# A change to a kernel

A Trainium2 kernel in raw Bass. Each change is traced through the code before it is run; then its result is given, and at the end why.

## The inputs

From the reference program:

~~~python
D_MODEL = 1024
BATCH = 1
SEQ = 256
DEPTH = 2
N_MEM = 256
EPS = 1e-6
A_WIDTH = D_MODEL // 2
A_CONV = 3
B_HEADS = 8
B_HEAD_DIM = D_MODEL // (2 * B_HEADS)
DILATED_PATTERN = ((128, 1), (512, 4), (2048, 16))
C_HEADS = 8
C_HEAD_DIM = D_MODEL // C_HEADS
C_CONV = 4
C_CHUNK = 64
X_HEADS = 4
X_HEAD_DIM = 64
D_FF = 2816
N_EXPERTS = 8
TOP_K = 2
D_FF_EXPERT = D_FF // 2
N_EVEN = (DEPTH + 1) // 2
N_ODD = DEPTH // 2
N_META = 16
BLOCK = 128
D_INNER = 2 * D_MODEL
SSD_HEAD_DIM = 64
SSD_HEADS = D_INNER // SSD_HEAD_DIM
SSD_GROUPS = 8
SSD_HEADS_PER_GROUP = SSD_HEADS // SSD_GROUPS
SSD_STATE = 128
CONV_WIDTH = 4
CONV_DIM = D_INNER + 2 * SSD_GROUPS * SSD_STATE
ATTN_HEAD_DIM = 64
ATTN_Q_HEADS = D_MODEL // ATTN_HEAD_DIM
ATTN_KV_HEADS = ATTN_Q_HEADS // 4
ATTN_REP = ATTN_Q_HEADS // ATTN_KV_HEADS
D_ATTN = ATTN_Q_HEADS * ATTN_HEAD_DIM
D_KV = ATTN_KV_HEADS * ATTN_HEAD_DIM
WINDOW = 128
ROPE_THETA = 10000.0
N_BRANCH = 2
D_FF_2 = 4 * D_MODEL
def setup_inputs(seed=0):
    out = dict(first_inputs(seed))
    for name, value in second_inputs(seed + 1).items():
        if name != "x":
            out[name + "_2"] = value
    return out
def setup_inputs(seed=0):
    import zlib
    import numpy as np
    out = dict(_drawn_inputs(seed))
    spreads = {}
    factors = {'norm_xattn': 8.0,
     'ev_k_norm': 2.894,
     'xa_q_norm': 2.935,
     'norm1_g_2': 3.955,
     'b_gate_2': 8.0,
     'conv_b_2': 8.0,
     'd_skip_2': 64.0,
     'ssd_norm_g_2': 5.996,
     'q_norm_g_2': 8.0,
     'k_norm_g_2': 8.0,
     'sinks_2': 26.243,
     'norm2_g_2': 2.953}
    for name, (base, spread) in spreads.items():
        noise = np.random.default_rng([zlib.crc32(name.encode()), seed]).standard_normal(out[name].shape)
        drawn = base * np.exp(spread * noise) if base else spread * noise
        out[name] = jnp.asarray(drawn.astype(out[name].dtype))
    for name, factor in factors.items():
        out[name] = (out[name] * factor).astype(out[name].dtype)
    return out
~~~

## The kernel

This version passes the check below. Parts that the changes do not touch are left out, as marked.

~~~python
from contextlib import ExitStack
import numpy as np
import concourse.bass as bass
from concourse import mybir
F32 = mybir.dt.float32
F32R = mybir.dt.float32r
U32 = mybir.dt.uint32
ALU = mybir.AluOpType
ACT = mybir.ActivationFunctionType
AX_X = mybir.AxisListType.X
P = 128
D = 1024
# ... lines 13 to 24 left out
DELTA_LEVELS = 7
# ... lines 26 to 28 left out
SSD_HEADS, SSD_GROUPS, SSD_R, SSD_P = 32, 8, 4, 64
# ... lines 30 to 68 left out
def plan_stream():
    plan, order = {}, []
    for name, kind, size in STREAM:
# ... lines 72 to 93 left out
        plan[name] = segs
# ... lines 95 to 98 left out
    for seg in order:
# ... lines 100 to 102 left out
        seg.unit_base, seg.part_base, seg.slot_base = units_before, parts_before, slots_before
# ... lines 104 to 133 left out
    for seg, after in zip(order, order[1:] + [None]):
        seg.after = after
# ... lines 136 to 138 left out
    return plan, order, slots_before
def split_segment(seg, n):
    a = Segment(seg.name, n, seg.slots, seg.units, seg.unit0)
    b = Segment(seg.name, seg.iters - n, seg.slots, seg.units, 0)
    for s, done in ((a, 0), (b, n)):
# ... lines 144 to 147 left out
        s.unit_base = seg.unit_base + done * len(seg.units)
        s.part_base = seg.part_base + done * seg.parts
        s.slot_base = seg.slot_base + done * len(seg.slots)
    a.after, b.after = b, seg.after
# ... lines 152 to 167 left out
    at, out = 0, {}
# ... lines 169 to 174 left out
        self.sem, self.base = sem, 0
    def at(self, n):
        return self.base + n
# ... lines 178 to 181 left out
        self.sem, self.count = sem, 0
# ... lines 183 to 186 left out
class Program:
    def __init__(self, nc, ctx, block, upto):
        self.nc, self.ctx, self.block, self.upto = nc, ctx, block, upto
        self.counts = {}
        self.plan, self.order, self.n_slots = plan_stream()
        end = self.order[-1]
        if end.iters > 1:
            self.plan[end.name] = self.order[-1:] = list(split_segment(end, end.iters - 1))
            self.plan[end.name][1].unit0 = (end.iters - 1) * len(end.units)
# ... lines 196 to 200 left out
        self.unit_free = self.sem("unit_free")
# ... lines 202 to 224 left out
        self.ps = ctx.enter_context(nc.psum_tensor("ps", [P, 8, 512], F32))
    def sem(self, name):
        return self.ctx.enter_context(self.nc.semaphore(name))
    def counted(self, name):
        if name not in self.counts:
            self.counts[name] = Counted(self.sem(name))
        return self.counts[name]
    def par(self, name, first=0, n=1):
        at = self.par_at[name][0] + first
# ... lines 234 to 237 left out
        at, size = self.con_at[name]
# ... lines 239 to 256 left out
    def stage_end(self):
        self.stages += 1
        goal = 3 * self.stages
        for start in (self.block.tensor, self.block.scalar, self.block.vector):
            @start
            def _(eng):
                eng.drain().then_inc(self.stage_done, 1)
                eng.wait_ge(self.stage_done, goal)
# ... lines 265 to 270 left out
def at_dyn(view, first, n, size=None):
    return view[:, first:first + n] if isinstance(first, int) else view[:, bass.ds(first, n)]
# ... lines 273 to 296 left out
def gemm(p, name, xs, T, act_unit=None, dve_unit=None, signals=(), pair=lambda j: j % 2, before=None,
         act_late=None):
    for seg in p.plan[name]:
        nu = len(seg.units)
        @p.block.tensor
        def _(pe):
            def body(i):
                for j, unit in enumerate(seg.units):
                    number = seg.unit_base + j + 1
                    if number > 2:
                        pe.wait_ge(p.unit_free, i * nu + (number - 2))
                    used = sorted({c[0] for chunk in unit for c in chunk})
                    for s in used:
# ... lines 310 to 313 left out
                        for w, parts in ((p.w_high, (0, 1)), (p.w_low, (0,))):
                            if w is p.w_low and s in seg.first_used[j]:
                                pe.wait_ge(p.split, number)
                            for c, chunk in enumerate(unit):
                                for n, (slot, k, col, xk, which) in enumerate(chunk):
                                    if slot != s:
                                        continue
                                    for x in parts:
                                        if before is not None and w is p.w_high and x == 0:
                                            before(pe, i, j, n)
                                        mm = pe.matmul(p.ps[:, 2 * pair(j) + c, 0:T], w[:, b, col:col + P], xs[which][x][:, xk, 0:T],
# ... lines 325 to 328 left out
        for unit_fn, split_fn, start in ((act_unit, round_slot, p.block.scalar), (dve_unit, rest_slot, p.block.vector)):
            @start
            def _(eng):
                def body(i):
                    for j, unit in enumerate(seg.units):
# ... lines 334 to 340 left out
                        if unit_fn is not None:
                            eng.wait_ge(p.part_done, i * seg.parts + (seg.part_base + seg.part_end[j]))
                            unit_fn(eng, i, i * nu + (seg.unit0 + j), j, p.ps[:, 2 * pair(j):2 * pair(j) + len(unit), 0:T])
# ... lines 344 to 350 left out
    for name, n in signals:
        p.counted(name).close(n)
def take_copy(p, dst, T, per=2, func=ACT.Copy):
    def unit(act, i, u, j, bank):
        act.activation(at_dyn(dst, per * u, per)[:, :, 0:T], bank, func).then_inc(p.unit_free, 1)
    return unit
def take_add(p, dst, T, per):
    def unit(dve, i, u, j, bank):
        out = at_dyn(dst, per * u, per)[:, :, 0:T]
        dve.tensor_tensor(out, bank, out, ALU.add).then_inc(p.unit_free, 1)
    return unit
def split_activations(p, src, n, T, dst=None):
    high, low = dst or (p.high[:, 0:n, 0:T], p.low[:, 0:n, 0:T])
    done = p.counted("high_ready")
    @p.block.scalar
    def _(act):
        for k in range(0, n, 4):
            m = min(4, n - k)
            act.activation(high[:, k:k + m], src[:, k:k + m], ACT.Copy).then_inc(done.sem, 1)
    @p.block.vector
    def _(dve):
        for c, k in enumerate(range(0, n, 4)):
            m = min(4, n - k)
            dve.wait_ge(done.sem, done.at(c + 1))
            dve.tensor_tensor(low[:, k:k + m], src[:, k:k + m], high[:, k:k + m].bitcast(F32), ALU.subtract)
    done.close(-(-n // 4))
    p.stage_end()
    return [(high, low)]
def norm(p, src, gain, gain0, T):
    sq = p.u[:, :, 0:T]
    half = KD // 2
    squares, sums, means, roots = (p.counted(n) for n in ("squares_ready", "sums_ready", "means_ready", "roots_ready"))
    normed, high = p.counted("normed"), p.counted("high_ready")
    @p.block.scalar
    def _(act):
        act.activation(sq[:, 0:half], src[:, 0:half, 0:T], ACT.Square).then_inc(squares.sem, 1)
        act.wait_ge(means.sem, means.at(1))
        act.activation(p.rstd[:, 0:T], p.rstd[:, 0:T], ACT.Sqrt).then_inc(roots.sem, 1)
        for c in range(2):
            act.wait_ge(normed.sem, normed.at(c + 1))
            act.activation(p.high[:, c * half:(c + 1) * half, 0:T], p.u[:, c * half:(c + 1) * half, 0:T], ACT.Copy).then_inc(high.sem, 1)
    @p.block.tensor
    def _(pe):
        pe.wait_ge(squares.sem, squares.at(2))
        for k in range(KD):
            mm = pe.matmul(p.ps[:, 7, 0:T], p.con("ones"), sq[:, k], start=(k == 0), stop=(k == KD - 1))
        mm.then_inc(sums.sem, 1)
    @p.block.vector
    def _(dve):
        dve.tensor_tensor(sq[:, half:], src[:, half:KD, 0:T], src[:, half:KD, 0:T], ALU.mult).then_inc(squares.sem, 1)
        dve.wait_ge(sums.sem, sums.at(1))
        dve.tensor_scalar(p.rstd[:, 0:T], p.ps[:, 7, 0:T], 1.0 / D, EPS, ALU.mult, ALU.add).then_inc(means.sem, 1)
        dve.wait_ge(roots.sem, roots.at(1))
        p.dve_steps.link(dve, dve.reciprocal(p.rstd[:, 0:T], p.rstd[:, 0:T]))
        for k in range(KD):
            ins = dve.scalar_tensor_tensor(p.u[:, k, 0:T], src[:, k, 0:T], p.par(gain, gain0 + k), p.rstd[:, 0:T], ALU.mult, ALU.mult)
            if k % half == half - 1:
                ins.then_inc(normed.sem, 1)
        for c in range(2):
            dve.wait_ge(high.sem, high.at(c + 1))
            ks = slice(c * half, (c + 1) * half)
            dve.tensor_tensor(p.low[:, ks, 0:T], p.u[:, ks, 0:T], p.high[:, ks, 0:T].bitcast(F32), ALU.subtract)
    for s, n in ((squares, 2), (sums, 1), (means, 1), (roots, 1), (normed, 2), (high, 2)):
        s.close(n)
    p.stage_end()
    return [(p.high, p.low)]
def head_norm(p, x, gains, T, heads, scale, eps, group=1):
# ... lines 418 to 422 left out
    squares, sums, means, roots, inverse, spread, scaled = (p.counted(s) for s in (
# ... lines 424 to 427 left out
    def _(act):
        for b, (c, m) in enumerate(pieces):
            if b >= 2:
                act.wait_ge(sums.sem, sums.at(b - 1))
            act.activation(sq[:, 4 * (b % 2):4 * (b % 2) + m], x[:, c:c + m], ACT.Square).then_inc(squares.sem, 1)
        act.wait_ge(means.sem, means.at(1))
        act.activation(rstd, rstd, ACT.Sqrt).then_inc(roots.sem, 1)
# ... lines 435 to 452 left out
    def _(dve):
        dve.wait_ge(sums.sem, sums.at(len(pieces)))
        dve.tensor_scalar(rstd, p.ps[0:rows, 7, 0:T], scale, eps, ALU.mult, ALU.add).then_inc(means.sem, 1)
        if heads == 2:
            dve.tensor_copy(picks.rearrange("r (c m) -> r c m", m=P // 2), p.con("ident", n=rows, rows=rows)[:, :, None].to_broadcast([rows, rows, P // 2]))
        dve.wait_ge(roots.sem, roots.at(1))
        dve.reciprocal(rstd, rstd).then_inc(inverse.sem, 1)
        for g in range(ng):
            dve.wait_ge(spread.sem, spread.at(g + 1))
            for c in range(g * group, (g + 1) * group):
                ins = dve.scalar_tensor_tensor(x[:, c], x[:, c], gains[c], p.ps[:, g % 7, 0:T], ALU.mult, ALU.mult)
            ins.then_inc(scaled.sem, 1)
    for s, k in ((squares, len(pieces)), (sums, len(pieces)), (means, 1), (roots, 1), (inverse, 1), (spread, ng), (scaled, ng)):
        s.close(k)
    p.stage_end()
def to_tokens(p, src, n_chunks, tiles, dst, T):
    groups = [(i, o, n, c, min(4, n_chunks - c)) for i, (o, n) in enumerate(tiles) for c in range(0, n_chunks, 4)]
    turned, moved = p.counted("turned"), p.counted("moved")
    @p.block.tensor
    def _(pe):
        for g, (i, o, n, c0, m) in enumerate(groups):
            if g >= 4:
                pe.wait_ge(moved.sem, moved.at(g - 3))
            for c in range(m):
                mm = pe.transpose(p.ps[0:n, 4 + g % 4, c * P:(c + 1) * P], src[:, c0 + c, o:o + n], p.con("ident"))
            mm.then_inc(turned.sem, 1)
    @p.block.scalar
    def _(act):
        for g, (i, o, n, c0, m) in enumerate(groups):
            act.wait_ge(turned.sem, turned.at(g + 1))
            act.activation(dst[0:n, i, c0 * P:(c0 + m) * P], p.ps[0:n, 4 + g % 4, 0:m * P], ACT.Copy).then_inc(moved.sem, 1)
    turned.close(len(groups))
    moved.close(len(groups))
    p.stage_end()
def from_tokens(p, src, dst, tiles):
    groups = [(i, o, n, c) for i, (o, n) in enumerate(tiles) for c in (0, 4)]
    turned, moved = p.counted("turned"), p.counted("moved")
    @p.block.tensor
    def _(pe):
        pe.wait_ge(p.loaded, p.n_loads)
        for g, (i, o, n, c0) in enumerate(groups):
            if g >= 4:
                pe.wait_ge(moved.sem, moved.at(g - 3))
            for c in range(4):
                mm = pe.transpose(p.ps[:, 4 + g % 4, c * P:c * P + n], src[0:n, i, (c0 + c) * P:(c0 + c + 1) * P],
                                  p.con("ident", n=n, rows=n))
            mm.then_inc(turned.sem, 1)
    @p.block.scalar
    def _(act):
        for g, (i, o, n, c0) in enumerate(groups):
            act.wait_ge(turned.sem, turned.at(g + 1))
            bank = p.ps[:, 4 + g % 4, :].rearrange("p (c t) -> p c t", t=P)
            act.activation(dst[:, c0:c0 + 4, o:o + n], bank[:, :, 0:n], ACT.Copy).then_inc(moved.sem, 1)
    turned.close(len(groups))
    moved.close(len(groups))
    p.stage_end()
def attention(p, items, scale, at):
    masked, at = p.area(at, 3, L2)
    probs, at = p.area(at, 4, L2)
    turned_p, at = p.area(at, 3, 3, P)
    small, at = p.area(at, 4, 8)
    names = ("scores_ready", "masked_ready", "exp_ready", "probs_ready", "probs_turned", "turned_ready", "heads_ready", "heads_moved")
    scores, mask_ok, exp_ok, prob_ok, turn_ok, tcopy_ok, head_ok, moved = (p.counted(n) for n in names)
# ... lines 516 to 579 left out
    def _(act):
# ... lines 581 to 591 left out
        def do_copy(i):
# ... lines 593 to 596 left out
            bank = p.ps[:, 3 + i % 3, 0:3 * P].rearrange("p (n t) -> p n t", t=P)
# ... lines 598 to 604 left out
            for r, (n, m, rows) in enumerate(runs):
                ins = act.activation(turned_p[0:rows, i % 3, n:m, 0:t["nq"]], bank[0:rows, n:m, 0:t["nq"]], ACT.Copy)
# ... lines 607 to 621 left out
    p.stage_end()
# ... lines 623 to 634 left out
def layer_even(p):
    T = SEQ
    proj, at = p.area(p.a0, 24, T)
    padded, at = p.area(at, 4, T + A_CONV - 1)
    cat, at = p.area(at, 8, T)
    v_tok, at = p.area(at, 2, 512)
    x = norm(p, p.h, "norm_mix", 0, T)
    gemm(p, "ev_in", x, T, act_unit=take_copy(p, proj, T))
    p.stage_end()
    gb, gc, xc, q, k, v = (proj[:, 4 * i:4 * i + 4] for i in range(6))
    @p.block.vector
    def _(dve):
        dve.memset(padded[:, :, 0:A_CONV - 1], 0.0)
        p.dve_steps.link(dve, dve.tensor_tensor(padded[:, :, A_CONV - 1:], gc, xc, ALU.mult))
        for c in range(4):
            w = lambda j: p.par("ev_conv", j * 4 + c)
            p.dve_steps.link(dve, dve.tensor_scalar(cat[:, c], padded[:, c, 0:T], w(0), None, ALU.mult))
            for j in range(1, A_CONV):
                p.dve_steps.link(dve, dve.scalar_tensor_tensor(cat[:, c], padded[:, c, j:j + T], w(j), cat[:, c], ALU.mult, ALU.add))
        dve.tensor_tensor(cat[:, 0:4], cat[:, 0:4], gb, ALU.mult)
# ... lines 655 to 658 left out
    gemm(p, "ev_out", x, T, dve_unit=take_add(p, p.h, T, 2))
    p.stage_end()
def memory_heads(p, layer):
    T = SEQ
    kv, at = p.area(p.a0, 4, T)
    x = norm(p, p.mem, "norm_mem", KD * layer, T)
    gemm(p, f"xa_kv{layer}", x, T, act_unit=take_copy(p, kv, T))
    p.stage_end()
    k = p.mem_k[:, 2 * layer:2 * layer + 2]
    @p.block.scalar
    def _(act):
        p.act_steps.link(act, act.activation(k, kv[:, 0:2], ACT.Copy))
    head_norm(p, k, [p.par("xa_k_norm", layer)] * 2, T, 2, 1.0 / 64, EPS)
    to_tokens(p, kv[:, 2:4], 2, TILES1, p.mem_v[:, 2 * layer:2 * layer + 2], T)
def cross_attention(p, layer):
    T = SEQ
    q, at = p.area(p.a0, 2, T)
    o, at = p.area(at, 2, T)
    x = norm(p, p.h, "norm_xattn", KD * layer, T)
    gemm(p, f"xa_q{layer}", x, T, act_unit=take_copy(p, q, T))
    p.stage_end()
# ... lines 680 to 684 left out
    gemm(p, f"xa_o{layer}", x, T, dve_unit=take_add(p, p.h, T, 2))
    p.stage_end()
def gated_hidden(p, hidden, silu, prod, kt, weight=None):
    T = SEQ
    gated, product, high = p.counted("gate_ready"), p.counted("product_ready"), p.counted("high_ready")
    up = p.counted("up_ready")
    def act_unit(act, i, u, j, bank):
        if j >= kt:
            return
        act.activation(silu[:, j % 2], bank[:, 0], ACT.Silu).then_inc(gated.sem, 1)
        act.wait_ge(product.sem, u + product.at(1))
        act.activation(chunk(0, u, j), prod[:, j % 2], ACT.Copy).then_inc(high.sem, 1)
    def chunk(part, u, j):
        return (at_dyn(hidden[part], u, 1) if weight is None else hidden[part][:, j:j + 1])[:, 0]
    def dve_unit(dve, i, u, j, bank):
        top = bank[:, 1]
        if weight is not None:
            dve.tensor_tensor(prod[:, j % 2], top, at_dyn(weight, i, 1)[:, 0], ALU.mult).then_inc(up.sem, 1)
# ... lines 703 to 707 left out
        dve.tensor_tensor(chunk(1, u, j), prod[:, j % 2], chunk(0, u, j).bitcast(F32), ALU.subtract).then_inc(p.unit_free, 1)
    return act_unit, dve_unit
def dense_ffn(p):
    T, kt = SEQ, D_FF // P
    hidden, at = p.split_area(p.a0, kt, T)
    silu, at = p.area(at, 2, T)
    prod, at = p.area(at, 2, T)
    x = norm(p, p.h, "norm_ffn", 0, T)
    act_unit, dve_unit = gated_hidden(p, hidden, silu, prod, kt)
    gemm(p, "ff_gu", x, T, act_unit, dve_unit, [("gate_ready", kt), ("product_ready", kt), ("high_ready", kt)])
    p.stage_end()
    gemm(p, "ff_down", [hidden], T, dve_unit=take_add(p, p.h, T, 1))
    p.stage_end()
def conv_silu(p, name, dst, T, weights, w0, n_chunks, bias, b0, units, at):
    padded, at = p.area(at, 4, T + 3)
    acc, at = p.area(at, 4, T)
    step = p.counted("conv_step")
    unit_base = p.plan[name][0].unit_base
    @p.block.vector
    def _(dve):
        p.dve_steps.link(dve, dve.memset(padded[:, :, 0:3], 0.0))
    def act_unit(act, i, u, j, bank):
        b = 2 * (j % 2)
        act.activation(padded[:, b:b + 2, 3:3 + T], bank, ACT.Copy)
        for c in range(2):
            w = p.par_dyn(weights, 2 * u + (w0 + 3 * n_chunks + c))
            if bias is None:
                ins = act.activation(acc[:, b + c], bank[:, c], ACT.Copy, scale=w)
            else:
                ins = act.activation(acc[:, b + c], bank[:, c], ACT.Identity, scale=w, bias=p.par_dyn(bias, 2 * u + (b0 + c)))
        ins.then_inc(p.unit_free, 1)
    def act_late(act, u, j):
        b = 2 * (j % 2)
        act.wait_ge(step.sem, 6 * u + step.at(6))
        act.activation(at_dyn(dst, 2 * u, 2)[:, :, 0:T], acc[:, b:b + 2], ACT.Silu)
    def dve_unit(dve, i, u, j, bank):
        b = 2 * (j % 2)
        dve.wait_ge(p.unit_free, u + (unit_base + 1))
# ... lines 746 to 751 left out
    return dict(act_unit=act_unit, dve_unit=dve_unit, signals=[("conv_step", 6 * units)], act_late=act_late)
def layer_odd(p):
    T, H = SEQ, C_HEADS
    qkv, at = p.area(p.a0, 24, T)
    x = norm(p, p.h, "norm_mix", KD, T)
    rows, at = p.area(at, 8, T)
    top = at
    small_ok = p.counted("small_ready")
# ... lines 760 to 762 left out
    def _(pe):
        for s in range(2):
            for k in range(KD):
                mm = pe.matmul(p.ps[0:H, 6 + s, 0:T], p.par("od_small", 16 * k + 8 * s, 8), p.u[:, k, 0:T], start=(k == 0), stop=(k == KD - 1))
        mm.then_inc(small_ok.sem, 1)
# ... lines 768 to 770 left out
    def _(dve):
        p.dve_steps.link(dve, dve.tensor_scalar(t[0], t[1], na, -1.0, ALU.mult, ALU.mult))
        for c in range(2):
            s = slice(c * DELTA_CHUNK, (c + 1) * DELTA_CHUNK)
            dve.tensor_tensor_scan(gcum[:, s], t[0][:, s], t[0][:, s], 0.0, ALU.add, ALU.bypass)
    p.stage_end()
    conv = conv_silu(p, "od_in", qkv, T, "od_conv", 0, 24, None, 0, 12, top)
    segs = p.plan["od_in"]
    p.plan["od_qkv"], p.plan["od_gate"] = ([s] for s in split_segment(segs[0], 3))
    gemm(p, "od_qkv", x, T, **conv)
    p.stage_end()
    q, k, v = qkv[:, 0:8], qkv[:, 8:16], qkv[:, 16:24]
    head_norm(p, qkv[:, 0:16], [C_DIM ** -0.5] * 8 + [1.0] * 8, T, 1, 1.0, EPS)
    out, at = p.area(top, 8, T)
    state, at = p.area(at, 8, C_DIM)
    cols, at = p.area(at, 2, 5, H)
# ... lines 787 to 790 left out
    gate, _ = p.area(keep, 8, T)
    gemm(p, "od_gate", x, T, act_unit=take_copy(p, gate, T, func=ACT.Silu))
    p.stage_end()
    @p.block.vector
    def _(dve):
        dve.tensor_tensor(out, out, gate, ALU.mult)
    p.stage_end()
    x = split_activations(p, out, 8, T)
    gemm(p, "od_out", x, T, dve_unit=take_add(p, p.h, T, 2))
    p.stage_end()
def softplus_rows(p, bank, bias, a_log, t, na, also=None):
    ready, args, tables = p.counted("small_ready"), p.counted("softplus_arg_ready"), p.counted("softplus_table_ready")
    @p.block.vector
    def _(dve):
        link = p.dve_steps.link
        dve.wait_ge(ready.sem, ready.at(1))
        link(dve, dve.tensor_scalar(t[0], bank, bias, None, ALU.add))
        link(dve, dve.tensor_scalar(t[1], t[0], -1.0, None, ALU.mult))
        dve.tensor_tensor(t[1], t[0], t[1], ALU.min).then_inc(args.sem, 1)
        dve.wait_ge(tables.sem, tables.at(1))
        dve.tensor_scalar(t[2], t[1], 1.0, None, ALU.add).then_inc(args.sem, 1)
        dve.wait_ge(tables.sem, tables.at(2))
        link(dve, dve.scalar_tensor_tensor(t[4], t[2], -1.0, t[1], ALU.add, ALU.subtract))
        link(dve, dve.reciprocal(t[2], t[2]))
        link(dve, dve.tensor_tensor(t[4], t[4], t[2], ALU.mult))
        link(dve, dve.tensor_tensor(t[3], t[3], t[4], ALU.subtract))
        link(dve, dve.scalar_tensor_tensor(t[1], t[0], 0.0, t[3], ALU.max, ALU.add))
    @p.block.scalar
    def _(act):
        act.wait_ge(ready.sem, ready.at(1))
        if also is not None:
            act.activation(also[0], also[1], ACT.Sigmoid)
        act.activation(na, a_log, ACT.Exp)
        act.wait_ge(args.sem, args.at(1))
        act.activation(t[1], t[1], ACT.Exp).then_inc(tables.sem, 1)
        act.wait_ge(args.sem, args.at(2))
        act.activation(t[3], t[2], ACT.Ln).then_inc(tables.sem, 1)
# ... lines 828 to 830 left out
def delta_chunk(p, c, q, k, v, beta, gcum, out, cols, state, at):
# ... lines 832 to 834 left out
    R, at = big(at)
    DT, at = big(at)
    X, at = big(at)
    Tm, at = big(at)
    Um, at = big(at)
    NT, at = big(at)
    CT, at = big(at)
    S = state[:, :, 0:C_DIM]
    banks = lambda b, m=2: p.ps[:, b:b + m, :].rearrange("p b (h t) -> p (b h) t", t=n)
    pe_ok, act_ok, dve_ok = p.counted("products_ready"), p.counted("scalar_ready"), p.counted("vector_ready")
# ... lines 845 to 847 left out
    L, G = DELTA_LEVELS, H // 2
    groups = [slice(g * G, (g + 1) * G) for g in range(2)]
    pe_end, act_end, dve_end = 2 + 4 * L, 1 + 2 * L, 3 + 4 * L
    @p.block.tensor
    def _(pe):
# ... lines 853 to 865 left out
        for l in range(L):
            for g in range(2):
                pe.wait_ge(dve_ok.sem, dve_ok.at(4 + 4 * l + g))
                for h in range(g * G, (g + 1) * G):
                    mm = pe.matmul(banks(0)[:, h], CT[:, h], Tm[:, h], start=True, stop=True)
                mm.then_inc(pe_ok.sem, 1)
            for g in range(2):
                pe.wait_ge(act_ok.sem, act_ok.at(2 + 2 * l + g))
                for h in range(g * G, (g + 1) * G):
# ... lines 875 to 908 left out
    def _(dve):
# ... lines 910 to 924 left out
        def level_ct(l, g):
            level = p.con("levels", l * P, P)[:, None, :].to_broadcast([P, G, n])
# ... lines 927 to 973 left out
    p.stage_end()
def moe(p):
    T, E = SEQ, N_EXPERTS
    combine, at = p.area(p.a0, E, T)
    hidden, at = p.split_area(at, D_FFE // P, T)
    silu, at = p.area(at, 2, T)
    prod, at = p.area(at, 2, T)
    lg, at = p.area(at, 2, 8 * 8)
    comb_rows, at = p.area(at, 1, T)
    x = norm(p, p.h, "norm_ffn", KD, T)
    logits, exps, weighed, rows_ok = (p.counted(s) for s in ("logits_ready", "router_exp_ready", "weights_ready", "weight_rows_ready"))
    @p.block.tensor
    def _(pe):
        for i in range(2):
            for k in range(KD):
                mm = pe.matmul(p.ps[:, 4 + i, 0:E], p.u[:, k, i * P:(i + 1) * P], p.par("router", 8 * k, 8), start=(k == 0), stop=(k == KD - 1))
            mm.then_inc(logits.sem, 1)
        pe.wait_ge(weighed.sem, weighed.at(2))
        for i in range(2):
            mm = pe.transpose(p.ps[0:E, 6, i * P:(i + 1) * P], lg[:, i, 56:64], p.con("ident"))
        mm.then_inc(logits.sem, 1)
        pe.wait_ge(rows_ok.sem, rows_ok.at(1))
        for e in range(E):
            mm = pe.matmul(p.ps[:, e, 0:T], p.con("ident", first=e, n=1, rows=E).to_broadcast([E, P]), comb_rows[0:E, 0], start=True, stop=True)
        mm.then_inc(logits.sem, 1)
# ... lines 999 to 1008 left out
            link(dve, dve.tensor_copy(idx, p.indices[:, i]))
            dve.tensor_tensor(diff, top[:, 1:2], top[:, 0:1], ALU.subtract).then_inc(exps.sem, 1)
            dve.wait_ge(exps.sem, exps.at(2 * i + 2))
            link(dve, dve.tensor_scalar(w1, w2, 1.0, None, ALU.add))
            link(dve, dve.reciprocal(w1, w1))
            link(dve, dve.tensor_tensor(w2, w2, w1, ALU.mult))
            a, b = lg[:, i, 32:40], lg[:, i, 40:48]
            dve.tensor_scalar(a, p.con("iota"), idx[:, 0:1], w1, ALU.is_equal, ALU.mult)
            link(dve, dve.tensor_scalar(b, p.con("iota"), idx[:, 1:2], w2, ALU.is_equal, ALU.mult))
            dve.tensor_tensor(lg[:, i, 56:64], a, b, ALU.add).then_inc(weighed.sem, 1)
    @p.block.scalar
    def _(act):
        for i in range(2):
            act.wait_ge(exps.sem, exps.at(2 * i + 1))
            act.activation(lg[:, i, 26:27], lg[:, i, 24:25], ACT.Exp).then_inc(exps.sem, 1)
        act.wait_ge(logits.sem, logits.at(3))
        act.activation(comb_rows[0:E, 0], p.ps[0:E, 6, 0:T], ACT.Copy).then_inc(rows_ok.sem, 1)
        act.wait_ge(logits.sem, logits.at(4))
        act.activation(combine, p.ps[:, :, 0:T], ACT.Copy)
    logits.close(4)
    exps.close(4)
    weighed.close(2)
    rows_ok.close(1)
    p.stage_end()
    seg = p.plan["moe"][0]
    kt, nu = D_FFE // P, len(seg.units)
    act_unit, gate_dve = gated_hidden(p, hidden, silu, prod, kt, combine)
    def act_fn(act, i, u, j, bank):
        if j < kt:
            act_unit(act, i, i * kt + j, j, bank)
    def dve_fn(dve, i, u, j, bank):
        if j < kt:
            gate_dve(dve, i, i * kt + j, j, bank)
        else:
            m = j - kt
            dve.tensor_tensor(p.h[:, m, 0:T], bank[:, 0], p.h[:, m, 0:T], ALU.add).then_inc(p.unit_free, 1)
    def before(pe, i, j, k):
        if j == kt and k >= kt - 2:
            pe.wait_ge(p.unit_free, i * nu + (seg.unit_base + k + 1))
    n = kt * N_EXPERTS
    gemm(p, "moe", [x[0], hidden], T, act_fn, dve_fn, [("gate_ready", n), ("product_ready", n), ("high_ready", n), ("up_ready", n)],
         pair=lambda j: moe_pair(j, kt, nu), before=before)
    p.stage_end()
def moe_pair(j, kt, nu):
    return 2 if j == nu - 1 else j % 2
def layer_two(p, l):
    T = L2
    xs, at = p.area(p.a0, 32, T)
    rows, at = p.area(at, 2, T)
    at_q = at
    x = norm(p, p.h, "norm1", KD * l, T)
    small_ok = p.counted("small_ready")
    H = SSD_HEADS
    dt, acum = rows[0:H, 0], rows[0:H, 1]
    tmp, _ = p.area(at_q, 5, T)
    t = [tmp[0:H, 0], dt, tmp[0:H, 1], tmp[0:H, 2], tmp[0:H, 3]]
    na = tmp[0:H, 4, 0:1]
    @p.block.tensor
    def _(pe):
        for k in range(KD):
            mm = pe.matmul(p.ps[0:H, 7, 0:T], p.par("w_dt", (l * KD + k) * H, H), p.u[:, k, 0:T], start=(k == 0), stop=(k == KD - 1))
        mm.then_inc(small_ok.sem, 1)
    softplus_rows(p, p.ps[0:H, 7, 0:T], p.par("dt_bias", l)[0:H], p.par("a_log", l)[0:H], t, na)
    @p.block.vector
    def _(dve):
        p.dve_steps.link(dve, dve.tensor_scalar(t[0], dt, na, -1.0, ALU.mult, ALU.mult))
        for o, n in CHUNKS2:
            dve.tensor_tensor_scan(acum[:, o:o + n], t[0][:, o:o + n], t[0][:, o:o + n], 0.0, ALU.add, ALU.bypass)
    p.stage_end()
    conv = conv_silu(p, f"xbc{l}", xs, T, "conv_w", l * CONV2 * 32, 32, "conv_b", l * 32, 16, at_q)
    gemm(p, f"xbc{l}", x, T, **conv)
    p.stage_end()
    ssd(p, l, xs, dt, acum, at_q)
    y = xs[:, 0:16]
    z, at = p.area(p.a0 + 16 * T, 16, T)
# ... lines 1084 to 1090 stand in the diff
        for c in range(2):
# ... lines 1092 to 1101 stand in the diff
    x = split_activations(p, y, 16, T, y_split)
    merged, _ = p.area(p.a0, 8, T)
    def gated_unit(dve, i, u, j, bank):
        dve.tensor_tensor(at_dyn(merged, u, 1), bank, at_dyn(gates, u, 1), ALU.mult).then_inc(p.unit_free, 1)
    gemm(p, f"ssd_down{l}", x, T, dve_unit=gated_unit)
    p.stage_end()
    at = p.a0 + 8 * T
    o, at = p.area(at, 8, T)
    kd, at = p.area(at, 4, T)
    v_tok, at = p.area(at, 3, 256)
    rot, at = p.area(at, 2, T)
    k = kv[:, 0:2]
    qk, _ = p.area(p.a0 + 48 * T, 10, T)
    head_norm(p, qk, [p.par("q_norm", l)] * 8 + [p.par("k_norm", l)] * 2, T, 2, 1.0 / 64, EPS)
    rotary(p, qk, 10, T)
    @p.block.scalar
    def _(act):
        for h in range(KV_HEADS):
            lo = 64 * (h % 2)
            for half in range(2):
                act.activation(kd[64 * half:64 * half + 64, h], k[lo:lo + 64, h // 2], ACT.Copy)
    to_tokens(p, kv[:, 2:4], 2, CHUNKS2, v_tok, T)
    items = []
    for h in range(ATTN_HEADS):
        lo, g = 64 * (h % 2), h // 4
        for i, (first, nq) in enumerate(CHUNKS2):
            nk = first + nq
            items.append(dict(
                nq=nq, nk=nk, tiles=CHUNKS2[:i + 1], part=lo, sink=p.par("sinks", l * 16 + h)[0:nq],
                mask=p.con("window", i * L2, nk, rows=nq), q=q[lo:lo + 64, h // 2, first:first + nq], k=kd[lo:lo + 64, g, 0:nk],
                v=[v_tok[0:m, n, 64 * g:64 * g + 64] for n, (_, m) in enumerate(CHUNKS2[:i + 1])],
                out=o[lo:lo + 64, h // 2, first:first + nq]))
    attention(p, items, ATTN_DIM ** -0.5, at)
    product = p.counted("gated_product_ready")
    def merge_unit(dve, i, u, j, bank):
        dve.tensor_tensor(rot, bank, gates[:, 2 * u + 8:2 * u + 10], ALU.mult).then_inc(product.sem, 1)
        dve.wait_ge(product.sem, product.at(u + 1))
        m = merged[:, 2 * u:2 * u + 2]
        dve.tensor_tensor(m, m, rot, ALU.add).then_inc(p.unit_free, 1)
        dve.wait_ge(p.unit_free, p.plan[f"attn_down{l}"][0].unit_base + u + 1)
    x = split_activations(p, o, 8, T)
    gemm(p, f"attn_down{l}", x, T, dve_unit=merge_unit, signals=[("gated_product_ready", 4)])
    p.stage_end()
    x = split_activations(p, merged, 8, T)
    gemm(p, f"w_o{l}", x, T, dve_unit=take_add(p, p.h, T, 2))
    p.stage_end()
def rotary(p, x, n, T):
    swapped, rotated = p.counted("swapped"), p.counted("rotated")
    tmp = p.work[:, 0:4 * T].rearrange("p (k t) -> p k t", t=T)
    pairs = n // 2
    @p.block.tensor
    def _(pe):
        for b in range(pairs):
            if b >= 4:
                pe.wait_ge(rotated.sem, rotated.at(b - 3))
            for c in range(2):
                mm = pe.matmul(p.ps[:, 2 * (b % 4) + c, 0:T], p.con("swap"), x[:, 2 * b + c], start=True, stop=True)
            mm.then_inc(swapped.sem, 1)
    @p.block.vector
    def _(dve):
        wide = lambda name: p.con(name)[:, None, :].to_broadcast([P, 2, T])
        for b in range(pairs):
            pair = x[:, 2 * b:2 * b + 2]
            dve.wait_ge(swapped.sem, swapped.at(b + 1))
            t = tmp[:, 2 * (b % 2):2 * (b % 2) + 2]
            dve.tensor_tensor(t, p.ps[:, 2 * (b % 4):2 * (b % 4) + 2, 0:T], wide("sin"), ALU.mult).then_inc(rotated.sem, 1)
            p.dve_steps.link(dve, dve.tensor_tensor(pair, pair, wide("cos"), ALU.mult))
            dve.tensor_tensor(pair, pair, t, ALU.add)
    swapped.close(pairs)
    rotated.close(pairs)
    p.stage_end()
def ssd(p, l, xs, dt, acum, at):
    H, R, G = SSD_HEADS, SSD_R, SSD_GROUPS
    state, at = p.area(at, H * SSD_P)
    xdt, at = p.area(at, H * SSD_P)
    xdec = p.work[:, 0:H * SSD_P]
    b_tok, at = p.area(at, G * P)
    cols, at = p.area(at, 5, H)
    arg, at = p.area(at, 2, R, P)
    eR, at = p.area(at, 2, R, P)
    mt, at = p.area(at, 2, R, P)
    dt_t, ac_t, dec, gl, dd = (cols[:, i] for i in range(5))
    B, C = xs[:, 16:24], xs[:, 24:32]
    pe_ok, act_ok, dve_ok = p.counted("products_ready"), p.counted("scalar_ready"), p.counted("vector_ready")
    for ci, (o, n) in enumerate(CHUNKS2):
        last = ci == 2
        @p.block.tensor
        def _(pe):
            pe.transpose(p.ps[0:n, 0, 0:H], dt[:, o:o + n], p.con("ident", n=H, rows=H))
            pe.transpose(p.ps[0:n, 0, H:2 * H], acum[:, o:o + n], p.con("ident", n=H, rows=H))
            pe.matmul(p.ps[:, 1, 0:H], acum[:, o + n - 1:o + n].to_broadcast([H, P]), p.con("ident", n=H, rows=H), start=True, stop=True).then_inc(pe_ok.sem, 1)
            for b in range(4):
                for c in range(4):
                    mm = pe.transpose(p.ps[0:n, 2 + b, c * P:(c + 1) * P], xs[:, 4 * b + c, o:o + n], p.con("ident"))
            mm.then_inc(pe_ok.sem, 1)
            for b in range(2):
                for c in range(4):
                    mm = pe.transpose(p.ps[0:n, 6 + b, c * P:(c + 1) * P], B[:, 4 * b + c, o:o + n], p.con("ident"))
            mm.then_inc(pe_ok.sem, 1)
        @p.block.vector
        def _(dve):
            link = p.dve_steps.link
            dve.wait_ge(pe_ok.sem, pe_ok.at(1))
            dve.tensor_copy(dt_t[0:n], p.ps[0:n, 0, 0:H])
            dve.tensor_copy(ac_t[0:n], p.ps[0:n, 0, H:2 * H])
            link(dve, dve.tensor_copy(gl, p.ps[:, 1, 0:H]))
            dve.tensor_tensor(dec[0:n], gl[0:n], ac_t[0:n], ALU.subtract).then_inc(dve_ok.sem, 1)
            dve.wait_ge(pe_ok.sem, pe_ok.at(2))
            wide = lambda x: x[:, :, None].to_broadcast([n, H, SSD_P])
            rows = lambda x: x[0:n].rearrange("p (h d) -> p h d", d=SSD_P)
            link(dve, dve.tensor_tensor(rows(xdt), p.ps[0:n, 2:6, :].rearrange("p b (h d) -> p (b h) d", d=SSD_P), wide(dt_t[0:n]), ALU.mult))
            if not last:
                dve.wait_ge(act_ok.sem, act_ok.at(1))
                dve.tensor_tensor(rows(xdec), rows(xdt), wide(dec[0:n]), ALU.mult)
        @p.block.scalar
        def _(act):
            act.wait_ge(dve_ok.sem, dve_ok.at(1))
            act.activation(dec[0:n], dec[0:n], ACT.Exp).then_inc(act_ok.sem, 1)
            act.activation(gl, gl, ACT.Exp)
            act.wait_ge(pe_ok.sem, pe_ok.at(3))
            act.activation(b_tok[0:n].rearrange("p (b t) -> p b t", t=512), p.ps[0:n, 6:8, :], ACT.Copy)
        pe_ok.close(3)
        dve_ok.close(1)
        act_ok.close(1)
        p.stage_end()
        decays, cbs, ys, sts = (p.counted(s) for s in ("decay_rows_ready", "cb_ready", "y_ready", "state_ready"))
        args, exps, mts, ctaken, ytaken = (p.counted(s) for s in ("decay_args_ready", "decay_exp_ready", "mt_ready", "c_scaled_ready", "y_taken"))
        @p.block.tensor
        def _(pe):
            def first(g):
                if g >= 2:
                    pe.wait_ge(exps.sem, exps.at(g - 1))
                    pe.wait_ge(mts.sem, mts.at(g - 1))
                for r in range(R):
                    mm = pe.matmul(p.ps[:, g % 2, r * P:r * P + n], p.con("ident", first=4 * g + r, n=1, rows=H).to_broadcast([H, P]),
                                   acum[:, o:o + n], start=True, stop=True)
                mm.then_inc(decays.sem, 1)
                pe.matmul(p.ps[0:n, 2 + g % 2, 0:n], B[:, g, o:o + n], C[:, g, o:o + n], start=True, stop=True).then_inc(cbs.sem, 1)
            def second(g):
                pe.wait_ge(mts.sem, mts.at(g + 1))
                if ci:
                    pe.wait_ge(ctaken.sem, ctaken.at(g + 1))
                if g >= 2:
                    pe.wait_ge(ytaken.sem, ytaken.at(g - 1))
                for r in range(R):
                    h = 4 * g + r
                    lo = 64 * (r % 2)
                    out = p.ps[lo:lo + 64, 4 + g % 2, (r // 2) * P:(r // 2) * P + n]
                    mm = pe.matmul(out, xdt[0:n, h * 64:(h + 1) * 64], mt[0:n, g % 2, r, 0:n], start=True, stop=(ci == 0))
                    if ci:
                        mm = pe.matmul(out, state[:, h * 64:(h + 1) * 64], eR[:, g % 2, r, 0:n], start=False, stop=True)
# ... lines 1253 to 1263 stand in the diff
                act.wait_ge(decays.sem, decays.at(g + 1))
                if g >= 2:
                    act.wait_ge(ys.sem, ys.at(g - 1))
                bank = p.ps[:, g % 2, :].rearrange("p (r t) -> p r t", t=P)[:, :, 0:n]
                act.wait_ge(args.sem, args.at(g + 1))
                if ci:
                    act.activation(eR[:, g % 2, :, 0:n], bank, ACT.Exp)
                act.activation(arg[0:n, g % 2, :, 0:n], arg[0:n, g % 2, :, 0:n], ACT.Exp).then_inc(exps.sem, 1)
            for g in range(G):
                early(g)
        @p.block.vector
        def _(dve):
            def early(g):
                dve.wait_ge(decays.sem, decays.at(g + 1))
                bank = p.ps[0:n, g % 2, :].rearrange("p (r t) -> p r t", t=P)
                for r in range(R):
                    ins = dve.scalar_tensor_tensor(arg[0:n, g % 2, r, 0:n], bank[:, r, 0:n], ac_t[0:n, 4 * g + r:4 * g + r + 1],
                                                   p.con("below")[0:n, 0:n], ALU.subtract, ALU.add)
                ins.then_inc(args.sem, 1)
            def middle(g):
                dve.wait_ge(exps.sem, exps.at(g + 1))
                dve.wait_ge(cbs.sem, cbs.at(g + 1))
                cb = p.ps[0:n, 2 + g % 2, 0:n][:, None, :].to_broadcast([n, R, n])
                dve.tensor_tensor(mt[0:n, g % 2, :, 0:n], arg[0:n, g % 2, :, 0:n], cb, ALU.mult).then_inc(mts.sem, 1)
                if ci:
                    dve.tensor_tensor(eR[:, g % 2, :, 0:n], eR[:, g % 2, :, 0:n], C[:, g, o:o + n][:, None, :].to_broadcast([P, R, n]),
                                      ALU.mult).then_inc(ctaken.sem, 1)
            def late(g):
                dve.wait_ge(ys.sem, ys.at(g + 1))
                for c in range(2):
                    x = xs[:, 2 * g + c, o:o + n]
                    ins = dve.scalar_tensor_tensor(x, x, p.par("d_skip", l * 16 + 2 * g + c), p.ps[:, 4 + g % 2, c * P:c * P + n], ALU.mult, ALU.add)
                if not last:
                    st = state[:, g * 256:(g + 1) * 256]
                    new = p.ps[:, 6 + g % 2, 0:256]
                    if ci:
                        s4 = st.rearrange("p (r d) -> p r d", d=SSD_P)
                        p.dve_steps.link(dve, dve.tensor_tensor(s4, s4, gl[:, 4 * g:4 * g + 4][:, :, None].to_broadcast([P, R, SSD_P]), ALU.mult))
                        ins = dve.tensor_tensor(st, st, new, ALU.add)
                    else:
# ... lines 1304 to 1313 stand in the diff
            s.close(G)
        if ci:
            ctaken.close(G)
        p.stage_end()
def mlp_two(p, l):
    T = L2
    hidden, at = p.split_area(p.a0, FF2 // P, T)
    relu, at = p.area(at, 2, T)
    square, at = p.area(at, 4, T)
    x = norm(p, p.h, "norm2", KD * l, T)
    seg = p.plan[f"up{l}"][0]
    squared, high = p.counted("squares_ready"), p.counted("high_ready")
    def act_unit(act, i, u, j, bank):
        b = 2 * (j % 2)
        act.activation(relu, bank, ACT.Relu).then_inc(p.unit_free, 1)
        act.wait_ge(squared.sem, u + squared.at(1))
        act.activation(at_dyn(hidden[0], 2 * u, 2), square[:, b:b + 2], ACT.Copy).then_inc(high.sem, 1)
    def dve_unit(dve, i, u, j, bank):
        b = 2 * (j % 2)
        dve.wait_ge(p.unit_free, u + (seg.unit_base + 1))
        dve.tensor_tensor(square[:, b:b + 2], relu, relu, ALU.mult).then_inc(squared.sem, 1)
        dve.wait_ge(high.sem, u + high.at(1))
        dve.tensor_tensor(at_dyn(hidden[1], 2 * u, 2), square[:, b:b + 2], at_dyn(hidden[0], 2 * u, 2).bitcast(F32), ALU.subtract)
    gemm(p, f"up{l}", x, T, act_unit, dve_unit, [("squares_ready", 16), ("high_ready", 16)])
    p.stage_end()
    gemm(p, f"down{l}", [hidden], T, dve_unit=take_add(p, p.h, T, 1))
    p.stage_end()
def build(nc, weights, params, consts, x, mem, meta, out, upto=10):
    with ExitStack() as ctx:
        block = None
        p = Program(nc, ctx, block, upto)
        p.mem_k, at = p.area(0, 4, SEQ)
        p.mem_v, at = p.area(at, 4, SEQ)
        first_a0 = at
        tok_in, at = p.area(at, 4, D)
        meta_tok, at = p.area(at, 1, D)
        p.mem, at = p.area(at, KD, SEQ)
        mem_end = at
        p.block = ctx.enter_context(nc.Block())
        p.n_loads = 16 * 5
        @p.block.sync
        def _(sp):
            sp.dma_start(p.consts[:], consts).then_inc(p.loaded, 16)
            sp.dma_start(tok_in[:, 0:2], x[0].rearrange("(i p) d -> p i d", p=P)).then_inc(p.loaded, 16)
            sp.dma_start(tok_in[:, 2:4], mem[0].rearrange("(i p) d -> p i d", p=P)).then_inc(p.loaded, 16)
            sp.dma_start(p.params[:], params).then_inc(p.loaded, 16)
            sp.dma_start(meta_tok[0:N_META, 0], meta).then_inc(p.loaded, 16)
            for seg in p.order:
                def body(i):
                    n = len(seg.slots)
                    for j, cols in enumerate(seg.slots):
                        s = seg.ring[j]
                        if seg.ring_free0[j] > 0:
                            sp.wait_ge(p.split, i * n + seg.ring_free0[j])
                        index = i * n + (seg.slot_base + j)
                        src = weights[index] if isinstance(index, int) else weights[bass.ds(index, 1)].rearrange("a p c -> (a p) c")
                        sp.dma_start(p.ring[:, s, 0:cols], src[:, 0:cols]).then_inc(p.full[s], 16)
                repeat(sp, seg.iters, body)
        first = p.order[0]
        @p.block.scalar
        def _(act):
            round_slot(p, act, first, 0, 0)
        @p.block.vector
        def _(dve):
            rest_slot(p, dve, first, 0, 0)
        x_tiles = ((0, P), (P, P))
        from_tokens(p, tok_in[:, 0:2], p.h, x_tiles)
        from_tokens(p, tok_in[:, 2:4], p.mem, x_tiles)
        p.a0 = first_a0
        meta_h = ctx.enter_context(nc.sbuf_tensor("meta_h", [P, KD, N_META], F32))
        from_tokens(p, meta_tok, meta_h, ((0, N_META),))
        for layer in range(2):
            memory_heads(p, layer)
        stages = [
            lambda: layer_even(p), lambda: cross_attention(p, 0), lambda: dense_ffn(p),
# ... lines 1389 to 1392 left out
        T = SEQ
        first = 0
        if upto > 6:
            @p.block.vector
            def _(dve):
                p.dve_steps.link(dve, dve.tensor_copy(p.u[:, :, 0:SEQ], p.h[:, :, 0:SEQ]))
                dve.tensor_copy(p.h[:, :, N_META:L2], p.u[:, :, 0:SEQ])
                dve.tensor_copy(p.h[:, :, 0:N_META], meta_h[:])
            p.stage_end()
# ... lines 1402 to 1406 left out
        res, _ = p.area(0, 2, D)
        to_tokens(p, p.h, KD, ((first, P), (first + P, P)), res, T)
        @p.block.sync
        def _(sp):
            sp.wait_ge(p.stage_done, 3 * p.stages)
            sp.dma_start(out[0].rearrange("(i p) d -> p i d", p=P), res).then_inc(p.stored, 16)
            sp.wait_ge(p.stored, 16)
def pack_weights(a):
    _, order, n_slots = plan_stream()
    w = np.zeros((n_slots, P, SLOT), np.asarray(a["x"]).dtype)
    at = 0
# ... lines 1418 to 1551 left out
~~~

## The check

Each version is built for the chip and then run in the instruction-level simulator with its race detector on. The run must end, and the outputs must be finite and agree with the reference within bounds. A version can fail by a data race, a semaphore race, a deadlock, NaN or inf, wrong values, a read of memory that it has not written, or a refusal by the build. The simulator fills memory that was never written with NaN and refuses most reads of bytes that still belong to an earlier tile. The race detector takes semaphore waits and drains, with what follows from them, as order. Queue order serves between TensorE's matmuls and transposes, except in the row-tile case below; on another engine it does not order a compute instruction's write after an earlier compute instruction's read, whatever the distance. It also counts as data races, when nothing orders them, two engines on one PSUM bank and 32-partition quadrant, reads included; two matmuls from different row tiles of one tiling mode into one bank and quadrant; and two Pool instructions in which different Q7 cores both read or both write the same 16 partitions, the cores being counted from each operand's start partition. A wait on an engine's compute instruction covers its earlier compute instructions. Most reads of SBUF or PSUM bytes last written under another tensor's name are refused, padding included.

## Change 1, to the kernel above

~~~diff
--- before.py
+++ after.py
@@ -1084,7 +1084,14 @@
     q, at = p.area(p.a0 + 48 * T, 8, T)
     kv, at = p.area(at, 4, T)
     gates, at = p.area(at, 16, T)
-    gemm(p, f"z{l}", x, T, act_unit=take_copy(p, z, T, func=ACT.Silu))
+    silu_ready = p.counted("z_ready")
+    def z_unit(act, i, u, j, bank):
+        act.activation(at_dyn(z, 2 * u, 2), bank, ACT.Silu).then_inc(silu_ready.sem, 1)
+    def y_unit(dve, i, u, j, bank):
+        dve.wait_ge(silu_ready.sem, u + silu_ready.at(1))
+        pair = at_dyn(y, 2 * u, 2)
+        dve.tensor_tensor(pair, pair, at_dyn(z, 2 * u, 2), ALU.mult).then_inc(p.unit_free, 1)
+    gemm(p, f"z{l}", x, T, z_unit, y_unit, [("z_ready", 8)])
     gemm(p, f"q{l}", x, T, act_unit=take_copy(p, q, T))
     gemm(p, f"kv{l}", x, T, act_unit=take_copy(p, kv, T))
     def gate_unit(act, i, u, j, bank):
@@ -1092,10 +1099,6 @@
             ins = act.activation(at_dyn(gates, 2 * u + c, 1)[:, 0], bank[:, c], ACT.Sigmoid, bias=p.par_dyn("b_gate", 2 * u + (l * 16 + c)))
         ins.then_inc(p.unit_free, 1)
     gemm(p, f"gate{l}", x, T, act_unit=gate_unit)
-    p.stage_end()
-    @p.block.vector
-    def _(dve):
-        dve.tensor_tensor(y, y, z, ALU.mult)
     p.stage_end()
     head_norm(p, y, [p.par("ssd_norm", l * 16 + c) for c in range(16)], T, 1, 1.0 / 256, EPS, group=2)
     y_split, _ = p.split_area(p.a0 + 16 * T, 16, T)
@@ -1253,11 +1256,11 @@
                 if not last:
                     mm = pe.matmul(p.ps[:, 6 + g % 2, 0:256], b_tok[0:n, g * P:(g + 1) * P], xdec[0:n, g * 256:(g + 1) * 256], start=True, stop=True)
                 mm.then_inc(ys.sem, 1)
-            for g in range(G + 1):
+            for g in range(G + 2):
                 if g < G:
                     first(g)
-                if g:
-                    second(g - 1)
+                if g >= 2:
+                    second(g - 2)
         @p.block.scalar
         def _(act):
             def early(g):
@@ -1304,10 +1307,10 @@
                         ins = dve.tensor_copy(st, new)
                 ins.then_inc(ytaken.sem, 1)
             for g in range(G + 2):
+                if 1 <= g <= G:
+                    middle(g - 1)
                 if g < G:
                     early(g)
-                if 1 <= g <= G:
-                    middle(g - 1)
                 if g >= 2:
                     late(g - 2)
         for s in (decays, cbs, ys, args, exps, mts, ytaken):
~~~

### Trace

1. The diff, hunk by hunk.
- Hunk 1: the `z{l}` gemm gets `z_unit` (ScalarE, Silu of PSUM pair into `z`, increments new semaphore `z_ready`) and `y_unit` (VectorE, `y *= z`, increments `p.unit_free`).
- Hunk 2: removes one `p.stage_end()` and the whole-tile `y * z` product.
- Hunk 3: TensorE order in `ssd` becomes `first(g)`, then `second(g - 2)`; banks 0 to 7, semaphores `decays, cbs, ys, exps, mts, ctaken, ytaken`.
- Hunk 4: VectorE order becomes `middle(g - 1)`, `early(g)`, `late(g - 2)`; buffers `arg`, `mt`, `eR` (slot `g % 2`).

2. Hunk 1, counts. `z` has 16 chunks, two per unit, so u runs 0 to 7 and `z_ready` gets 8 increments, matching `("z_ready", 8)`. Unit u waits `u + silu_ready.at(1)`: base+1 for u=0, base+8 for u=7. `at` is evaluated inside `gemm` before `p.counted(name).close(n)`. The Silu of unit u writes `z[2u:2u+2]`, and the product reads those chunks after that wait. The semaphore has one incrementing engine.

3. Hunk 1, `unit_free` now has VectorE as incrementer for this gemm and ScalarE for the following `q`, `kv`, `gate` gemms, with no stage end between. Can a wait be met by mixed increments? Let B be the segment's `unit_base`. TensorE waits `unit_free >= number - 2`. The first `q` unit (number B+9) waits B+7; only VectorE's z increments exist then, so it means z unit 6 is done and bank pair 0 is free. The second `q` unit (B+10) waits B+8. Candidates: VectorE's z unit 7, or ScalarE's `q` unit 0 copy. ScalarE's `q` unit 0 needs only TensorE's unit B+9, which needs seven VectorE increments. No printed line orders that copy after VectorE's product of unit 7. So B+8 can be met by either increment. Bank pair 1 stays safe in data terms, since ScalarE's Silu of unit 7 precedes its `q` copy in queue order and the increment covers it. The split handshake (`p.split`, `rest_slot`, lines 334 to 350) is left out and may or may not place VectorE's unit 7 before TensorE's unit B+9. This is a possible semaphore race, in a stage after `ssd`.

4. Hunk 1, operands. `y = xs[:, 0:16]` was last written by `late` in `ssd`, closed by `p.stage_end()`. `z` starts at `p.a0 + 16 * T`, disjoint from `y`. The product has both inputs in SBUF from partition 0. The number of semaphores in use cannot be summed from the printed lines.

5. Hunk 2. The remaining `p.stage_end()` drains VectorE, so `head_norm` reads `y` after the last product. `goal = 3 * self.stages` and the final store wait follow the counter.

6. Hunks 3 and 4, queue orders for G = 8.
- TensorE: first0, first1, first2, second0, first3, second1, …, first7, second5, second6, second7.
- VectorE: early0, middle0, early1, middle1, early2, late0, middle2, early3, late1, …, middle7, late6, late7.
- ScalarE: early0 to early7, unchanged.

7. Is there a cycle? first2 waits `exps.at(1)` and `mts.at(1)`: ScalarE early0 and VectorE middle0, which need only first0 and early0. second0 waits `mts.at(1)`, already met. VectorE early2 waits `decays.at(3)` from first2, which precedes second0. late0 waits `ys.at(1)` from second0. ScalarE early2 waits `ys.at(1)` and `args.at(3)`, both delivered. middle2 waits `exps.at(3)`. first3 waits `exps.at(2)`, `mts.at(2)`, from early1 and middle1. second2 waits `mts.at(3)` and `ytaken.at(1)`, from middle2 and late0, neither behind second2. Last trips: second7 waits `mts.at(8)` (middle7, needing ScalarE early7, needing `ys.at(6)` from second5) and `ytaken.at(6)` from late5. All are reachable, so the run ends.

8. PSUM banks 0 and 1. first(g) overwrites bank `g % 2` after `exps.at(g - 1)`, the ScalarE read of trip g-2, which itself follows `args.at(g - 1)`. ScalarE reads the bank after `args.at(g + 1)`, so it does not overlap VectorE there. Closed by these waits.

9. Banks 2 and 3: first(g) waits `mts.at(g - 1)`, the read of `cb` in middle(g-2). Banks 4 to 7: second(g) waits `ytaken.at(g - 1)`. Both unchanged and sufficient.

10. `mt` slot `g % 2`. middle2 writes slot 0, read by second0. middle2 waits `exps.at(3)`; ScalarE early2 waited `ys.at(1)`, second0's last matmul. Ordered.

11. `eR` slot `g % 2`. ScalarE early(g) writes it after `ys.at(g - 1)`; second(g-2) waited `ctaken.at(g - 1)`, so VectorE's in-place product of trip g-2 is covered too.

12. `arg` slot `g % 2`. VectorE early2 writes `arg[0:n, 0, r, 0:n]`. Among the earlier accessors of slot 0 are ScalarE's Exp of trip 0 and VectorE's middle0, `dve.tensor_tensor(mt[...], arg[0:n, g % 2, :, 0:n], cb, ...)`. The second is a write after a read on one engine, which queue order does not cover. early2 waits `decays.at(3)` from first2, which waited `exps.at(1)` and `mts.at(1)`. `mts` is incremented by exactly that read. Ordered through TensorE. For g=7: `decays.at(8)`, first7, `mts.at(6)`, middle5 on slot 1. The same chain holds.

13. `C` and `xs`. middle reads `C = xs[:, 24:32]`; late writes `xs[:, 2g+c]`, chunks 0 to 15. Disjoint. `state` is read by second(g) and written by late(g) after `ys.at(g + 1)`. Increments per semaphore remain G each. The `ssd` hunks show no fault.

14. Back to step 3, with what the gemm's printed lines give. TensorE waits `pe.wait_ge(p.split, number)`, with a slot's number, before the low-weight matmuls of a slot that the unit uses first. `p.split` accompanies `rest_slot` on VectorE, and `build` issues the first slot's split ahead of the gemm, so splits run ahead of the units. Unit B+10's `unit_free` wait comes at its top. For closure, ScalarE's `q` unit 0 increment must follow VectorE's z unit 7 increment or TensorE's wait for B+8. Unit B+9 needs the split of its own slot. In the VectorE loop body the omitted lines 334 to 340 stand before `unit_fn`; a one-ahead split would issue that split in the trip of unit B+8, before the product of z unit 7, and so would not cover it. Lines 344 to 350 follow `unit_fn` and are also unseen. On the printed lines no wait places z unit 7's increment before the `q` unit 0 increment.

15. Every other place where the incrementer of `unit_free` changes engine has `p.stage_end()` between the gemms, for example `ff_gu` to `ff_down` and `up` to `down`, where the drain orders all increments. Here `gemm(p, f"z{l}", ...)` is followed directly by `gemm(p, f"q{l}", ...)`.

16. Weighing. Hunks 3 and 4 neither deadlock nor race. Hunk 1's data accesses are ordered. The remaining fault is the wait `unit_free >= B+8`, which either VectorE's last product or ScalarE's first `q` copy can meet, with no printed line ordering the two; the value B+9 still needs both. The unseen split lines could close it, which leaves room for a pass. The forecast is a semaphore race at the start of the `q` gemm.

Verdict before the run: it fails with a semaphore race (chance of passing: 36 in 100).

### Result

The version failed with a semaphore race.

~~~text
SemaphoreRace: Activation (I-11459) increments semaphore 104:unit_free from 256 to 257 and is not ordered after PE (I-11301)'s wait for it >= 256, which can be met by DVE (I-11230) (incremented it to 256) and also by this update: on hardware the wait may pass after either.
~~~

## Why change 1 failed

Another version passed the same check. Against the failing version:

~~~diff
--- before.py
+++ after.py
@@ -1084,14 +1084,12 @@
     q, at = p.area(p.a0 + 48 * T, 8, T)
     kv, at = p.area(at, 4, T)
     gates, at = p.area(at, 16, T)
-    silu_ready = p.counted("z_ready")
-    def z_unit(act, i, u, j, bank):
-        act.activation(at_dyn(z, 2 * u, 2), bank, ACT.Silu).then_inc(silu_ready.sem, 1)
+    z_base = p.plan[f"z{l}"][0].unit_base
     def y_unit(dve, i, u, j, bank):
-        dve.wait_ge(silu_ready.sem, u + silu_ready.at(1))
+        dve.wait_ge(p.unit_free, u + (z_base + 1))
         pair = at_dyn(y, 2 * u, 2)
-        dve.tensor_tensor(pair, pair, at_dyn(z, 2 * u, 2), ALU.mult).then_inc(p.unit_free, 1)
-    gemm(p, f"z{l}", x, T, z_unit, y_unit, [("z_ready", 8)])
+        dve.tensor_tensor(pair, pair, at_dyn(z, 2 * u, 2), ALU.mult)
+    gemm(p, f"z{l}", x, T, act_unit=take_copy(p, z, T, func=ACT.Silu), dve_unit=y_unit)
     gemm(p, f"q{l}", x, T, act_unit=take_copy(p, q, T))
     gemm(p, f"kv{l}", x, T, act_unit=take_copy(p, kv, T))
     def gate_unit(act, i, u, j, bank):
~~~

The rule comes from the message: an increment that could also satisfy a wait must be ordered after that wait or after the increments that the wait counted. `y_unit` ends in `.then_inc(p.unit_free, 1)` on VectorE, and the `q` gemm follows with no `p.stage_end()`, incrementing from ScalarE in `take_copy`. With B the `unit_base` of `z`, the second `q` unit (number B+10) waits for B+8, likely the 256 of the message. The first `q` unit waits for only B+7. Its copy (likely I-11459) and the last `y_unit` product (likely I-11230) can therefore each bring the count to B+8. In the original kernel the same wait and copy were safe because ScalarE alone incremented through `z`, `q`, `kv` and `gate`.

The repair cures this. `take_copy(p, z, T, func=ACT.Silu)` increments again, the product loses its increment, and `dve.wait_ge(p.unit_free, u + (z_base + 1))` orders it after the Silu. `p.stage_end()` drains the products before `head_norm`.

On the printed lines only the checker objects (chip not run). The wait guards a bank pair last read by the final Silu. The product waits for that Silu, and the copy follows it on ScalarE, whose queue the Trainium skill, "PSUM — Partial Sum Buffer", calls strict FIFO.

The trace in hindsight. Step 3 decided it: it named the wait for B+8 and both candidate increments, matching the engines in the message. Step 15 is false in one example: from `ff_gu` to `ff_down` the incrementer does not change engine, since the `dve_unit` of `gated_hidden` and `take_add` both increment `p.unit_free` on VectorE. Its other example, `up` to `down`, holds.

Step 14 rested on left-out lines and a guessed one-ahead split; the result shows that those lines do not order the copy's increment after TensorE's wait. Step 16's "the value B+9 still needs both" also rests on them: by the printed `unit_free` waits alone, seven VectorE increments plus two `q` copies reach B+9.

The passing version keeps the `ssd` reordering and the removed stage, which bears out steps 5 to 13 in the simulator, and it also adds no semaphore, so step 4's doubt about the count does not arise there. The trace named no second fault.

To carry over. When a change moves the increment of a shared counting semaphore such as `unit_free` to another engine, check the first waits of the next gemm: if no `stage_end` lies between, list which engines' increments can each reach the awaited value.
